# A change to a kernel

A Trainium2 kernel in Tile. Each change is traced through the code before it is run; then its result is given, and at the end why.

## The inputs

From the reference program:

~~~python
D_MODEL = 1024
BATCH = 1
SEQ = 256
DEPTH = 2
A_HEADS = 4
A_DK = 64
A_DV = 64
B_HEADS = 8
B_GROUPS = 2
B_HPG = B_HEADS // B_GROUPS
B_DH = 64
C_HEADS = 4
C_DH = 64
MIX_WIDTH = A_HEADS * A_DV + B_HEADS * B_DH + C_HEADS * C_DH
D_FF = 4 * D_MODEL
ROPE_THETA = 500000.0
ROT_DIM = B_DH // 4
EPS = 1e-6
NEG_BIG = -1e30
POS_BIG = 1e30
TINY = 1e-30
HGRN_CHUNK = 64
CMP_BLOCK = 32
CMP_STRIDE = 16
CMP_HIDDEN = 128
SEL_BLOCK = 64
SEL_TOPK = 16
WINDOW = 512
NSA_QBLOCK = 64
FOX_QBLOCK = 128
IN_SPLIT = (
    A_HEADS * A_DK, A_HEADS * A_DK, A_HEADS * A_DV, A_HEADS * A_DV,
    B_HEADS * B_DH,
    B_GROUPS * B_DH, B_GROUPS * B_DH,
    B_GROUPS * B_DH, B_GROUPS * B_DH,
    B_GROUPS * B_DH, B_GROUPS * B_DH,
    3 * B_HEADS,
    C_HEADS * C_DH, C_HEADS * C_DH, C_HEADS * C_DH, C_HEADS,
)
IN_WIDTH = sum(IN_SPLIT)
CTX_LEN = 256
GRID_W = 64
HALF = 0.5
D_FF_2 = 2816
N_ADA = 9
CONV_CH = 384
CONV_K = 31
N_HEADS = 8
Q_LORA = 384
KV_LORA = 256
QK_NOPE = 64
def setup_inputs(seed=0):
    out = dict(first_inputs(seed))
    for name, value in second_inputs(seed + 1).items():
        if name != "x":
            out[name + "_2"] = value
    return out
def setup_inputs(seed=0):
    import zlib
    import numpy as np
    out = dict(_drawn_inputs(seed))
    spreads = {}
    factors = {'norm1_g': 2.701,
     'hgrn_lb_logits': 4.128,
     'hgrn_onorm_g': 7.458,
     'nsa_qn_g': 8.0,
     'nsa_kn_g': 8.0,
     'nsa_cmp_pos': 8.0,
     'fox_qn_g': 8.0,
     'fox_kn_g': 8.0,
     'fox_fb': 54.104,
     'ctx_2': 8.0,
     'c_ctx_2': 3.484,
     'b_ada_2': 5.036,
     'g_ffn1_2': 8.0,
     'g_mix_2': 8.0,
     'b_dw_2': 63.257,
     'ln_g_conv_2': 64.0,
     'ln_b_conv_2': 64.0,
     'b_pw_conv_2': 50.68,
     'g_qnorm_2': 8.0,
     'w_uq_2': 4.855,
     'g_kvnorm_2': 8.0,
     'b_fourier_2': 57.067,
     'b_bgate_2': 41.358,
     'g_ffn2_2': 8.0,
     'g_final_2': 7.745}
    for name, (base, spread) in spreads.items():
        noise = np.random.default_rng([zlib.crc32(name.encode()), seed]).standard_normal(out[name].shape)
        drawn = base * np.exp(spread * noise) if base else spread * noise
        out[name] = jnp.asarray(drawn.astype(out[name].dtype))
    for name, factor in factors.items():
        out[name] = (out[name] * factor).astype(out[name].dtype)
    return out
~~~

## The kernel

This version passes the check below. Parts that the changes do not touch are left out, as marked.

~~~python
import numpy as np
import concourse.bass as bass
import concourse.tile as tile
from concourse import mybir
F32 = mybir.dt.float32
F32R = mybir.dt.float32r
BF16 = mybir.dt.bfloat16
U32 = mybir.dt.uint32
AF = mybir.ActivationFunctionType
ALU = mybir.AluOpType
AX = mybir.AxisListType
DEPTH = 2
D = 1024
T = 256
# ... lines 15 to 17 left out
CH = 1024
DFF = 4096
DFF2 = 2816
NF2 = DFF2 // 128
# ... lines 22 to 26 left out
def _tiles(w, groups):
    k, m = w.shape
    t = w.reshape(k // 128, 128, m // 128, 128)
    parts = []
    for g in groups:
        parts.append(t[:, :, g, :].transpose(1, 0, 2, 3).reshape(128, -1))
    return np.concatenate(parts, axis=1)
# ... lines 34 to 37 left out
def _cols1():
    r = lambda a, n: np.arange(a, a + n)
    q = [np.concatenate([r(BQ + j * 64, 64), r(BQ + (4 + j) * 64, 64)]) for j in range(4)]
# ... lines 41 to 43 left out
def _host1(a, out):
    cols = np.concatenate(_cols1())
    r = lambda s, n: np.arange(s, s + n)
    tm2 = np.concatenate([r(BVS, 128), r(BVW, 128), r(BG, 24), r(CF, 4)])
    tm1 = np.concatenate([r(AI, 256), r(CV, 256)])
    rows = np.concatenate([r(0, 256)] + [np.concatenate([r(256 + j * 64, 64), r(512 + j * 64, 64)]) for j in range(4)]
                          + [r(768, 256)])
    for l in range(DEPTH):
        w = a['w_in'][l]
        out[f'w_in{l}'] = _tiles(w[:, cols], W1_GROUPS)
        out[f'w_tm1_{l}'] = w[:, tm1].reshape(8, 128, 512).transpose(1, 0, 2).reshape(128, -1)
        out[f'w_tm2_{l}'] = w[:, tm2].reshape(8, 128, 284).transpose(1, 0, 2).reshape(128, -1)
        wo = a['w_o'][l][rows]
# ... lines 57 to 63 stand in the diff
WO_K = [6, 7, 0, 1, 2, 3, 4, 5]
P1 = {}
P2 = {}
PG = {}
def _layout():
    o = 0
    for n, w in (('n1', 8), ('n2', 8), ('qn', 1), ('kn', 1), ('fqn', 1), ('fkn', 1), ('on', 1), ('fb', 4), ('pos', 64)):
        P1[n] = (o, w)
        o += w
    P1['_'] = (0, o)
# ... lines 74 to 78 left out
    P2['_'] = (0, o)
# ... lines 80 to 83 left out
    PG['_'] = (0, o)
_layout()
def _params(a):
    cols = []
    dup = lambda v: np.concatenate([v, v])[:, None]
    for l in range(DEPTH):
        pos = a['nsa_cmp_pos'][l].reshape(2, 2, 16, 64)
        pos = pos.transpose(3, 1, 0, 2).reshape(64, 64)
        cols += [_vec(a['norm1_g'][l]), _vec(a['norm2_g'][l]), dup(a['nsa_qn_g'][l]), dup(a['nsa_kn_g'][l]),
                 dup(a['fox_qn_g'][l]), dup(a['fox_kn_g'][l]), dup(a['hgrn_onorm_g'][l]),
                 np.broadcast_to(a['fox_fb'][l], (128, 4)), np.concatenate([pos, pos], axis=0)]
# ... lines 95 to 100 left out
    c = np.stack([_vec(a['c_2'][0]), _vec(a['c_ctx_2'])], axis=2).reshape(128, 16)
    cols += [lb, _vec(a['g_final_2']), c]
    return np.concatenate(cols, axis=1)
def _host2(a, out):
    r = lambda s, n: np.arange(s, s + n)
    zero = np.zeros((D, 64), a['w_in_2'].dtype)
    perm = np.concatenate([r(8, 8), r(0, 8), r(24, 8), r(16, 8)])
    for l in range(DEPTH):
        out[f'w_ada{l}'] = a['w_ada_2'][l]
        for f in (1, 2):
            w1 = a[f'w1_ffn{f}_2'][l].reshape(D, NF2, 1, 128)
# ... lines 112 to 118 stand in the diff
                w[:, 0:128], w[:, 384:512], w[:, 128:256], w[:, 512:640], w[:, 256:384], w[:, 640:768], w[:, 1440:1952]]
        out[f'w_in2_{l}'] = _tiles(np.concatenate(cols, axis=1), [[0, 1, 2]] + [[i] for i in range(3, 16)])
        uq = a['w_uq_2'][l].reshape(384, 8, 96)
        uq = np.concatenate([uq, uq[:, :, 64 + perm]], axis=2).reshape(384, 1024)
        out[f'w_uq{l}'] = _tiles(uq, [[i] for i in range(8)])
        ukv = a['w_ukv_2'][l].reshape(256, 8, 128)
        uk = ukv[:, :, :64].reshape(256, 512)
        out[f'w_uk{l}'] = _tiles(uk, [[i] for i in range(4)])
# ... lines 127 to 129 left out
        out[f'w_bg{l}'] = _tiles(bg, [[i] for i in range(24)])
        pw = _tiles(a['w_pw_conv_2'][l], [[i] for i in range(8)]).reshape(128, 8, 3, 128)
        om = _tiles(a['w_o_mla_2'][l], [[i] for i in range(8)]).reshape(128, 8, 4, 128)
        fo = _tiles(a['w_fourier_2'][l], [[i] for i in range(8)]).reshape(128, 8, 4, 128)
        out[f'w_mix{l}'] = np.concatenate([pw, om, fo], axis=2).reshape(128, 8 * 11 * 128)
        out[f'w_out{l}'] = _tiles(a['w_out_2'][l], [[i] for i in range(8)])
CB1 = {}
CB2 = {}
def _consts():
    f = np.float32
    eye = np.eye(128)
    com = np.concatenate([eye, np.ones((128, 128)),
                          np.concatenate([np.zeros((128, 128)), np.where(np.tril(np.ones((128, 128))) > 0, 0.0, NEG)], axis=1)],
                         axis=1).astype(f)
    half = 8
# ... lines 145 to 156 left out
    c2, s2 = rope(cend)
# ... lines 158 to 173 left out
    o, parts = 0, []
    for nm, v in (('c', c1), ('s', s1), ('cc', c2), ('cs', s2), ('perm', perm), ('bd', bd), ('tri', tri),
# ... lines 176 to 178 left out
        parts.append(v.astype(f))
    cb1 = np.concatenate(parts, axis=1)
    s_, t_ = np.meshgrid(np.arange(128), np.arange(128), indexing='ij')
    mk = []
    for i in range(7):
        b = 1 << i
        mk.append((s_ // (2 * b) == t_ // (2 * b)) & (s_ % (2 * b) < b) & (t_ % (2 * b) >= b))
    mk = np.concatenate(mk, axis=1).astype(np.uint32)
    cc = np.arange(128)
    ang = 2 * np.pi * ((cc[:, None] * cc[None, :]) % 128) / 128
    dc = np.concatenate([np.cos(ang), np.sin(ang)], axis=1)
    ang = 2 * np.pi * ((t[:, None] * t[None, :]) % T) / T
    sc = 1 / np.sqrt(128.0 * T)
    dt = np.stack([np.cos(ang) * sc, -np.sin(ang) * sc], axis=0).reshape(2, 2, 128, T).transpose(2, 0, 1, 3).reshape(128, 1024)
# ... lines 193 to 196 left out
    ang = np.concatenate([ar, ar, ac, ac], axis=1).astype(np.float64).T
    sg = np.where((np.arange(32) % 16) < 8, -1.0, 1.0)[:, None]
    tab = np.zeros((128, T))
    tab[64:96] = np.cos(ang)
    tab[96:] = np.sin(ang) * sg
    o, parts = 0, []
    for nm, v in (('dc', dc), ('dt', dt), ('tab', tab)):
        CB2[nm] = (o, v.shape[1])
        o += v.shape[1]
        parts.append(v.astype(f))
    cb2 = np.concatenate(parts, axis=1)
    return {'k_com': com, 'k_b1': cb1, 'k_mask': mk, 'k_b2': cb2}
class Stream:
    def __init__(self, k, ap, width=128, per=None):
        self.k, self.ap, self.w = k, ap, width
        self.per = per or CH // width
        self.n = ap.shape[1] // width
        self.i = 0
    def next(self):
        i = self.i
        self.i += 1
        c, j = divmod(i, self.per)
        if j == 0:
            n = min(self.per, self.n - i) * self.w
            self.hi, self.lo = self.k.load(self.ap[:, i * self.w:i * self.w + n], n)
        s = slice(j * self.w, (j + 1) * self.w)
        return self.hi[:, s], self.lo[:, s]
class Kernel:
    def __init__(self, tc, ctx, aps, out):
        self.tc, self.nc, self.a, self.out = tc, tc.nc, aps, out
        P = lambda **kw: ctx.enter_context(tc.tile_pool(**kw))
        self.pc = P(name="consts", bufs=1)
# ... lines 229 to 235 stand in the diff
    def S(self, w, name='s'):
        return self.ps_.tile([128, w], F32, name=name, tag='ti' if w <= 32 else 'sm', bufs=self.nbuf['ti' if w <= 32 else 'sm'])
    def PS(self, tag, n=512, name='p'):
        t = self.pp.tile([128, 512], F32, name=f"{tag}_{name}", tag=tag, bufs=self.pbuf[tag])
        return t if n == 512 else t[:, :n]
    def load(self, ap, n):
        nc = self.nc
        raw = self.U([128, CH], F32, 'wr', 'wr')
        nc.sync.dma_start(raw[:, :n], ap)
        hi = self.U([128, CH], F32R, 'wh', 'wh')
        lo = self.U([128, CH], F32R, 'wl', 'wl')
        nc.scalar.copy(hi[:, :n], raw[:, :n])
        nc.vector.tensor_sub(lo[:, :n], raw[:, :n], hi[:, :n])
        return hi, lo
    def split(self, src, hi, lo):
        self.nc.scalar.copy(hi, src)
        self.nc.vector.tensor_sub(lo, src, hi)
# ... lines 253 to 262 left out
    def act(self, out, in_, func, **kw):
        i = self.nc.scalar.activation(out, in_, func, **kw)
        self.follow(i, self.preload)
        self.tabled.append(i)
        return i
    def mm(self, o, l, r, start=True, stop=True, skip=False):
        self.nc.tensor.matmul(o, l, r, start=start, stop=stop, skip_group_check=skip)
    def mm3(self, o, wh, wl, ah, al, start, stop, loose=False):
        for i, (w, a) in enumerate(((wh, ah), (wh, al), (wl, ah))):
# ... lines 272 to 276 left out
    def groups(self, ws, outs, kt, act, kouter=False):
        seen = set()
        if kouter:
            for k in range(kt):
                for m, (o, bank) in enumerate(outs):
                    wh, wl = ws.next()
                    self.mm3(o, wh, wl, *act(k), start=k == 0 and bank not in seen, stop=False, loose=True)
                    seen.add(bank)
        else:
            for o, _ in outs:
                for k in range(kt):
                    wh, wl = ws.next()
                    self.mm3(o, wh, wl, *act(k), start=k == 0, stop=k == kt - 1)
    def rstd(self, ms, n, scale, name='r'):
# ... lines 291 to 295 left out
        nc.vector.tensor_scalar(v, ms, scale, EPS, op0=ALU.mult, op1=ALU.add)
        nc.vector.tensor_mul(t, r, r)
        nc.vector.scalar_tensor_tensor(t, v, -0.5, t, op0=ALU.mult, op1=ALU.mult)
        nc.vector.scalar_tensor_tensor(r, t, 1.5, r, op0=ALU.add, op1=ALU.mult)
        return r
    def setup(self):
        nc, a = self.nc, self.a
        T_ = lambda shape, dt, name: self.pc.tile(shape, dt, name=name)
        self.X = T_([128, 8, 512], F32, 'X')
# ... lines 305 to 307 left out
        nc.sync.dma_start(self.X[:, 0:4, 256:512], a['xT'].rearrange("p (k t) -> p k t", k=8)[:, 0:4])
        nc.sync.dma_start(self.X[:, 4:8, 256:512], a['xT'].rearrange("p (k t) -> p k t", k=8)[:, 4:8])
# ... lines 310 to 318 left out
        self.cb = self.U([128, a['k_b1'].shape[1]], F32, 'cb', 'cb1')
        nc.sync.dma_start(self.cb, a['k_b1'])
        nc.sync.dma_start(self.msk, a['k_mask'])
        nc.sync.dma_start(self.X[:, :, 0:256], a['ctxT'].rearrange("p (k t) -> p k t", k=8))
        self.mod = [T_([128, 72, 2], F32, f'mod{l}') for l in range(DEPTH)]
        self.lbt = T_([128, 2, 2, 2], F32, 'lbt')
        self.sil = T_([128, 8, 32], F32, 'sil')
        self.hwd = T_([128, 2, 93], F32, 'hwd')
    def start(self):
        nc = self.nc
        self.tables('silu_and_others')
        nc.gpsimd.memset(self.sil, 0.0)
        self.act(self.sil[:, :, 0:2], self.pg('c').rearrange("p (k w) -> p k w", w=2), AF.Silu)
        for i in range(2):
            nc.vector.tensor_scalar(self.hwd[:, i], self.p2(i, 'wdw'), 0.5, None, op0=ALU.mult)
        self.tables('natural_log_exp_and_others')
        self.lower_bounds()
    def p1(self, l, n, i=None):
        o, w = P1[n]
        o += l * P1['_'][1]
        return self.par[:, o:o + w] if i is None else self.par[:, o + i:o + i + 1]
    def p2(self, l, n, i=None):
        o, w = P2[n]
        o += 2 * P1['_'][1] + l * P2['_'][1]
        return self.par[:, o:o + w] if i is None else self.par[:, o + i:o + i + 1]
    def pg(self, n):
        o, w = PG[n]
        o += 2 * P1['_'][1] + 2 * P2['_'][1]
        return self.par[:, o:o + w]
    def c1(self, n):
        o, w = CB1[n]
        return self.cb[:, o:o + w]
    def c2(self, n):
        o, w = CB2[n]
        return self.cb[:, o:o + w]
    def lower_bounds(self):
# ... lines 355 to 368 left out
        nc.vector.tensor_scalar(L[:, :, 1], L[:, :, 0], -1.0, 1.0, op0=ALU.mult, op1=ALU.add)
    def sumsq(self, c):
        nc, X = self.nc, self.X
        ms = self.PS('pb', 256, 'ms')
        acc = None
        for j in range(4):
            sq = self.U([128, 2, 256], name='sq')
            nc.scalar.activation(sq, X[:, 2 * j:2 * j + 2, c], AF.Square)
            if 0 < j < 3:
                nc.gpsimd.tensor_tensor(sq, sq, acc, ALU.add)
# ... lines 379 to 383 left out
    def norm1(self, g):
        nc, X = self.nc, self.X
        ms = self.sumsq(slice(256, 512))
        r = self.rstd(ms, 256, 1.0 / D)
        H = []
        for j in range(4):
            z = self.U([128, 2, 256], name='z')
            hi, lo = self.U([128, 2, 256], F32R, name='hh'), self.U([128, 2, 256], F32R, name='hl')
            for i in range(2):
                k = 2 * j + i
                nc.vector.scalar_tensor_tensor(z[:, i], X[:, k, 256:512], g[:, k:k + 1], r, op0=ALU.mult, op1=ALU.mult)
                if j == 0:
                    self.split(z[:, i], hi[:, i], lo[:, i])
            if j:
                self.split(z, hi, lo)
            H += [(hi[:, i], lo[:, i]) for i in range(2)]
        return H
    def head_norm(self, p, g, rope=True):
# ... lines 402 to 405 left out
        ms = self.PS('pb', name='hms')
# ... lines 407 to 409 left out
        if rope:
            sw = self.PS('pb', name='hsw')
# ... lines 412 to 417 left out
            nc.gpsimd.tensor_tensor(z, z, z2, ALU.add)
# ... lines 419 to 422 left out
    def hgrn_gates(self, l, paf):
# ... lines 424 to 428 left out
        for pr in range(2):
            nc.vector.tensor_scalar(F[:, pr], F[:, pr], L[:, l, 1, pr:pr + 1], L[:, l, 0, pr:pr + 1], op0=ALU.mult, op1=ALU.add)
            nc.vector.tensor_scalar(K[:, pr], K[:, pr], L[:, l, 1, pr:pr + 1], None, op0=ALU.mult)
        nc.vector.tensor_scalar(F, F, TINY, None, op0=ALU.max)
        return F, K
    def hgrn_scores(self, F, K, Q):
# ... lines 435 to 437 left out
        def scores():
            out = []
            for hf in range(2):
                p = self.PS('pb', name='hg')
# ... lines 442 to 446 left out
                out.append(p.rearrange("p (m t) -> p m t", m=4))
            return out
        for hf, p in enumerate(scores()):
# ... lines 450 to 453 left out
        for i in range(7):
            yield
            b = 1 << i
            for hf, p in enumerate(scores()):
# ... lines 458 to 477 left out
        for _ in scores:
# ... lines 479 to 492 left out
        nc.vector.tensor_scalar(y, o, self.p1(l, 'on'), None, op0=ALU.mult)
# ... lines 494 to 498 left out
        hi, lo = self.U([128, 512], F32R, name='mxh'), self.U([128, 512], F32R, name='mxl')
# ... lines 500 to 505 left out
        nc.vector.tensor_reduce(m, v, axis=AX.X, op=ALU.max)
# ... lines 507 to 534 left out
    def compress_hidden(self, l, T2):
        nc = self.nc
        hp = self.PS('pb', 128, 'cmh')
# ... lines 538 to 552 left out
        nc.vector.tensor_reduce(x.rearrange("p (w n) -> p w n", w=2), ht.rearrange("p (w e n) -> p w n e", w=2, e=2),
                                axis=AX.X, op=ALU.add)
# ... lines 555 to 559 left out
    def compress_out(self, l, x, u):
# ... lines 561 to 568 left out
        w2 = self.U([128, 2, 64], name='cw2')
# ... lines 570 to 597 left out
    def cmp_attention(self, kc, Q, G):
# ... lines 599 to 609 left out
        for tt in range(2):
# ... lines 611 to 619 left out
        nc.vector.tensor_reduce(m, E3, axis=AX.X, op=ALU.max)
# ... lines 621 to 623 left out
        nc.vector.tensor_reduce(s, E3, axis=AX.X, op=ALU.add)
        nc.vector.tensor_scalar(s, s, TINY, None, op0=ALU.max)
        nc.vector.reciprocal(s, s)
        for tt in range(2):
# ... lines 628 to 630 left out
        for tt in range(2):
            nc.tensor.transpose(p[:, tt * 128:tt * 128 + 128], E[:, tt].rearrange("p h n -> p (h n)"), self.ident)
        PcT = self.U([128, 256], name='pct')
        nc.scalar.copy(PcT, p)
        return PcT
    def nsa(self, l, Q, KK, V2, G, PcT, vcz):
        nc = self.nc
        mix = []
        for hp in range(2):
            o = self.PS('po', name='nsao')
            for g in range(2):
                a = 2 * g + hp
# ... lines 643 to 646 left out
            for g in range(2):
                s = slice(64 * g, 64 * g + 64)
                p0 = self.PS('pa', name='s0')
                self.mm(p0.rearrange("p (m t) -> p m t", m=4), self.identb, self.maskb[:, None, 128:256].to_broadcast([128, 4, 128]))
                for i in range(2):
                    self.mm(p0[:, i * 256:i * 256 + 256].rearrange("p (b t) -> p b t", b=2), Q[2 * hp + i][s, 0:128], KK[s, :, 0:128],
                            False, True, True)
                p1 = []
                for i in range(2):
                    p = self.PS('pa', name='s1')
                    self.mm(p.rearrange("p (m t) -> p m t", m=2), self.identb, self.maskb[:, None, :].to_broadcast([128, 2, 256]))
                    self.mm(p.rearrange("p (b t) -> p b t", b=2), Q[2 * hp + i][s, 128:256], KK[s], False, True, True)
                    p1.append(p)
# ... lines 660 to 664 left out
                for i in range(2):
                    P = self.U([128, 512], name='P1')
                    self.softmax_p(p1[i], 2, 256, P, s1[:, 2 * i:2 * i + 2])
                    P1_.append(P)
                for tt, sm in enumerate((s0, s1)):
                    nc.vector.reciprocal(sm, sm)
                    gv = G[tt].rearrange("p (b g h) -> p g h b", b=3, g=2)[:, g, 2 * hp:2 * hp + 2, 1:3]
                    nc.vector.tensor_tensor(sm.rearrange("p (h b) -> p h b", b=2), sm.rearrange("p (h b) -> p h b", b=2), gv, ALU.mult)
# ... lines 673 to 676 left out
                for i in range(2):
                    p, t = self.transposes([P0[:, (2 * i + b // 2) * 128:(2 * i + b // 2 + 1) * 128] if b % 2 == 0 else
                                            P1_[i][:, (b // 2) * 256:(b // 2) * 256 + 128] for b in range(4)], 4)
                    (nc.scalar.copy if i == 0 else nc.vector.tensor_copy)(t, p)
                    T0.append(t)
# ... lines 682 to 690 left out
            self.split(o, hi, lo)
            mix += [(hi[:, i * 256:(i + 1) * 256], lo[:, i * 256:(i + 1) * 256]) for i in range(2)]
        return mix
    def fox_decay(self, l, pcf):
        nc = self.nc
        LF = []
        for tt in range(2):
            z, m, e = self.S(4, 'fz'), self.S(4, 'fm'), self.S(4, 'fe')
            nc.vector.tensor_tensor(z, pcf[tt], self.p1(l, 'fb'), ALU.add)
# ... lines 700 to 708 left out
            LF.append(lf)
        p = self.PS('pb', 256, 'fc')[0:36]
        self.mm(p, LF[0], self.c1('tri'))
        self.mm(p[:, 128:256], LF[1], self.c1('tri')[:, 0:128], False, True, True)
        A = self.U([128, 256], name='fA')
        nc.gpsimd.memset(A, 0.0)
        nc.vector.tensor_copy(A[0:32], p[0:32])
        nc.gpsimd.memset(A[32:36], 1.0)
        R = []
        for i in range(2):
# ... lines 719 to 721 left out
            nc.vector.tensor_tensor(t[32:36], p[32:36, None, :].to_broadcast([4, 2, 256]),
                                    self.c1('oh')[32:36, 2 * i:2 * i + 2, None].to_broadcast([4, 2, 256]), ALU.mult)
            R.append(t)
        return A, R
    def fox(self, l, Q, K, V, A, R):
        nc = self.nc
        o = self.PS('po', name='foxo')
        for hf in range(2):
            s = slice(64 * hf, 64 * hf + 64)
            p0, p1 = self.PS('pa', 256, 'f0'), self.PS('pa', name='f1')
            self.mm(p0.rearrange("p (m t) -> p m t", m=2), self.identb, self.maskb[:, None, 128:256].to_broadcast([128, 2, 128]))
            self.mm(p1.rearrange("p (m t) -> p m t", m=2), self.identb, self.maskb[:, None, :].to_broadcast([128, 2, 256]))
            for pr in range(2):
                a, b = p0[:, pr * 128:pr * 128 + 128], p1[:, pr * 256:pr * 256 + 256]
                self.mm(a, A[:, 0:128], R[pr][:, hf, 0:128], False, True, True)
                self.mm(b, A[:, 128:256], R[pr][:, hf], False, True, True)
# ... lines 738 to 742 left out
            sm = self.S(4, 's0')
            self.softmax_p(p0, 2, 128, P0, sm[:, 0:2])
            self.softmax_p(p1, 2, 256, P1_, sm[:, 2:4])
            nc.vector.reciprocal(sm, sm)
            self.scale_p(P0, 2, 128, sm[:, 0:2])
            self.scale_p(P1_, 2, 256, sm[:, 2:4])
            p, T0 = self.transposes([P0[:, (b // 2) * 128:(b // 2 + 1) * 128] if b % 2 == 0 else P1_[:, (b // 2) * 256:(b // 2) * 256 + 128]
                                     for b in range(4)], 4)
            nc.scalar.copy(T0, p)
# ... lines 752 to 759 left out
        hi, lo = self.U([128, 512], F32R, name='mxh'), self.U([128, 512], F32R, name='mxl')
        self.split(o, hi, lo)
        return [(hi[:, i * 256:(i + 1) * 256], lo[:, i * 256:(i + 1) * 256]) for i in range(2)]
    def token_major(self, ws, H, n):
        ps = [self.PS('pa', n, 'tm') for _ in range(2)]
        for k in range(8):
            wh, wl = ws.next()
            for tt in range(2):
                s = slice(tt * 128, tt * 128 + 128)
                ah, al = H[k][0][:, s], H[k][1][:, s]
                for i, (x, w) in enumerate(((ah, wh), (ah, wl), (al, wh))):
                    self.mm(ps[tt], x, w, k == 0 and i == 0, k == 7 and i == 2)
        return ps
    def block1(self, l):
        nc, a, X = self.nc, self.a, self.X
        H = self.norm1(self.p1(l, 'n1'))
        act = lambda k: H[k]
        ws = Stream(self, a[f'w_in{l}'])
        def pair(kouter=False):
            p = self.PS('pa', name='pj')
            return p, [(p[:, 0:256], p), (p[:, 256:512], p)]
        paf, o1 = pair()
        pag, o2 = pair()
        o1 = [(o, 0) for o, _ in o1]
        o2 = [(o, 1) for o, _ in o2]
        self.groups(ws, o1 + o2, 8, act, kouter=True)
# ... lines 786 to 790 left out
        pcmp, o1 = pair()
        self.groups(ws, o1, 8, act)
        cmp = self.compress(l, pcmp)
        tm2 = self.token_major(Stream(self, a[f'w_tm2_{l}'], 284, 3), H, 284)
        V2, G = [], []
        for tt in range(2):
            v = self.U([128, 256], name='v2')
            nc.vector.tensor_copy(v, tm2[tt][:, 0:256])
            g = self.S(24, 'gate')
            self.act(g, tm2[tt][:, 256:280], AF.Sigmoid)
            V2.append(v)
            G.append(g)
# ... lines 803 to 805 left out
        A, R = self.fox_decay(l, [t[:, 280:284] for t in tm2])
        qs = self.S(2, 'qs')
        nc.vector.tensor_scalar(qs[:, 0:1], self.p1(l, 'fqn'), 0.125, None, op0=ALU.mult)
        nc.vector.tensor_scalar(qs[:, 1:2], self.p1(l, 'qn'), 0.125, None, op0=ALU.mult)
        paq, o1 = pair()
        self.groups(ws, o1, 8, act)
# ... lines 812 to 814 left out
        pc, o1 = pair()
        self.groups(ws, o1, 8, act)
        FQ = self.head_norm(pc, qs[:, 0:1], rope=False)
        next(scores, None)
        pc, o1 = pair()
        self.groups(ws, o1, 8, act)
# ... lines 821 to 823 left out
        for i in range(2):
            pc, o1 = pair()
            self.groups(ws, o1, 8, act)
# ... lines 827 to 829 left out
        pc, o1 = pair()
        self.groups(ws, o1, 8, act)
        KK = self.head_norm(pc, self.p1(l, 'kn'))
        next(scores, None)
        PcT = self.cmp_attention(kc, Q, G)
        tm1 = self.token_major(Stream(self, a[f'w_tm1_{l}'], 512, 2), H, 512)
        V = []
        for tt in range(2):
            v = self.U([128, 512], name='v1')
            (nc.scalar.copy if tt else nc.vector.tensor_copy)(v, tm1[tt])
            V.append(v)
        next(scores, None)
        mc = self.fox(l, FQ, FK, V, A, R)
        ma = self.hgrn(l, scores, V, gt)
        mb = self.nsa(l, Q, KK, V2, G, PcT, vcz)
        mix = ma + mb + mc
        ws = Stream(self, a[f'w_o{l}'])
        ps = [self.PS('pa', name='wo') for _ in range(4)]
        outs = [(ps[m // 2][:, (m % 2) * 256:(m % 2) * 256 + 256], m // 2) for m in range(8)]
        self.groups(ws, outs, 6, lambda k: mix[WO_K[k]], kouter=True)
        for b in range(4):
            for o, _ in outs[2 * b:2 * b + 2]:
                for k in range(6, 8):
                    self.mm3(o, *ws.next(), *mix[WO_K[k]], start=False, stop=False, loose=True)
            xv = X[:, 2 * b:2 * b + 2, 256:512]
            nc.vector.tensor_tensor(xv, xv, ps[b].rearrange("p (m t) -> p m t", m=2), ALU.add)
        H = self.norm1(self.p1(l, 'n2'))
        ws = Stream(self, a[f'w_up{l}'])
        acts = []
        def relu2(p):
            t = self.U([128, 512], name='rl')
            nc.scalar.activation(t, p, AF.Relu)
            nc.vector.tensor_mul(t, t, t)
# ... lines 863 to 883 stand in the diff
        for q in range(5):
# ... lines 885 to 894 stand in the diff
            nc.scalar.copy(s[:m], p[:m])
            t = self.PS('ad', 4 * m, 'adt')
            for b in range(4):
                nc.tensor.transpose(t[:, b * m:b * m + m], s[:m, b * 128:b * 128 + 128], self.ident[:m, :m])
            dst = self.mod[l][:, q * 16:q * 16 + 4 * n].rearrange("p (c b) w -> p c b w", b=4)
            src = t.rearrange("p (b c w) -> p c b w", b=4, w=32)[:, :, :, 0:2]
            o = P2['bada'][0]
            bias = self.p2(l, 'bada')[:, q * 16:q * 16 + 4 * n].rearrange("p (c b) -> p c b", b=4)
            for i in range(2):
                nc.vector.tensor_tensor(dst[:, :, :, i], src[:, :, :, i], bias, ALU.add)
        for i, g in enumerate(('gf1', 'gmix', 'gf2')):
            sc = self.mod[l][:, 24 * i + 8:24 * i + 16]
            nc.vector.scalar_tensor_tensor(sc, sc, 1.0, self.p2(l, g)[:, :, None].to_broadcast([128, 8, 2]), op0=ALU.add, op1=ALU.mult)
            gt = self.mod[l][:, 24 * i + 16:24 * i + 24]
            nc.vector.tensor_scalar(gt, gt, 0.5, None, op0=ALU.mult)
    def norm2(self, l, i, streams):
        nc, X = self.nc, self.X
        self.tables('natural_log_exp_and_others')
        R = {}
        for s in streams:
# ... lines 915 to 917 left out
        H = []
        for k in range(8):
            hi, lo = self.U([128, 512], F32R, name='hh'), self.U([128, 512], F32R, name='hl')
            z = self.U([128, 512], name='z')
            for s in streams:
                c = slice(s * 256, s * 256 + 256)
                w = 1 - s
                A = self.mod[l][:, 24 * i + 8 + k, w:w + 1]
                B = self.mod[l][:, 24 * i + k, w:w + 1]
                nc.vector.scalar_tensor_tensor(z[:, c], X[:, k, c], A, R[s], op0=ALU.mult, op1=ALU.mult)
                nc.scalar.activation(hi[:, c], z[:, c], AF.Identity, bias=B)
                nc.vector.scalar_tensor_tensor(lo[:, c], z[:, c], B, hi[:, c], op0=ALU.add, op1=ALU.subtract)
            H.append((hi, lo))
        return H
    def residual(self, l, i, m, p, streams, off=0):
        nc, X = self.nc, self.X
        for s in streams:
            c = slice(s * 256, s * 256 + 256)
            g = self.mod[l][:, 24 * i + 16 + m, 1 - s:2 - s]
            nc.vector.scalar_tensor_tensor(X[:, m, c], p[:, s * 256 - off:s * 256 - off + 256], g, X[:, m, c], op0=ALU.mult, op1=ALU.add)
    def ffn2(self, l, f, i, streams):
        nc, a = self.nc, self.a
        H = self.norm2(l, i, streams)
        c = slice(0, 512) if len(streams) == 2 else slice(256, 512)
        n = 256 * len(streams)
        act = lambda k: (H[k][0][:, c], H[k][1][:, c])
# ... lines 944 to 958 stand in the diff
            nc.vector.tensor_mul(s, s, p3)
# ... lines 960 to 978 stand in the diff
        Y = []
        for i, p in enumerate(ps):
            sq, y = self.U([128, 512], name='nq')[:, :nt], self.U([128, 512], name='ny')[:, :nt]
            nc.scalar.activation(sq, p, AF.Square)
            nc.scalar.activation(y, p, AF.Copy, scale=gains[:, i:i + 1])
            self.mm(ms, self.ones, sq, i == 0, i == len(ps) - 1)
            Y.append(y)
        r = self.rstd(ms, nt, 1.0 / width, 'nr')
        out = []
        for y in Y:
            nc.vector.tensor_mul(y, y, r)
            hi, lo = self.U([128, 512], F32R, name='nh')[:, :nt], self.U([128, 512], F32R, name='nl')[:, :nt]
            self.split(y, hi, lo)
            out.append((hi, lo))
        return out
    def mixer2(self, l):
        nc, a = self.nc, self.a
        H = self.norm2(l, 1, (0, 1))
        last = l == DEPTH - 1
        streams = (1,) if last else (0, 1)
        ns = len(streams)
        c0 = 256 if last else 0
        nt = 512 - c0
        full = lambda k: (H[k][0], H[k][1])
        act = lambda k: (H[k][0][:, c0:], H[k][1][:, c0:])
        lat = nt - 256
        ws = Stream(self, a[f'w_in2_{l}'])
        acc = []
        def conv_in(i, pa, pg):
            t = self.U([128, 512], name='ct')[:, :nt]
            self.act(t, pg, AF.Tanh, scale=0.5)
            cv = self.ps_.tile([128, 2, 288], F32, name='cv', tag='cv', bufs=3)
            nc.gpsimd.memset(cv[:, :, 0:15], 0.0)
            nc.gpsimd.memset(cv[:, :, 271:286], 0.0)
            v = lambda x: x.rearrange("p (s t) -> p s t", t=256)
            nc.vector.scalar_tensor_tensor(cv[:, :ns, 15:271], v(t), 1.0, v(pa), op0=ALU.add, op1=ALU.mult)
            return cv
        def conv_taps(i, cv):
            yield
            ac = self.U([128, 512], name='ca')[:, :nt]
            v = ac.rearrange("p (s t) -> p s t", t=256)
            w = lambda k: self.hwd[:, l, i * CK + k:i * CK + k + 1]
            nc.vector.tensor_scalar(v, cv[:, :ns, 0:256], w(0), self.p2(l, 'bdw', i), op0=ALU.mult, op1=ALU.add)
            for k in range(1, CK):
                nc.vector.scalar_tensor_tensor(v, cv[:, :ns, k:k + 256], w(k), v, op0=ALU.mult, op1=ALU.add)
                yield
            acc.append(ac)
# ... lines 1026 to 1028 left out
        def taps(n):
            for _ in range(n):
                next(conv, None)
        ps = [self.PS('pa', name='ckv') for _ in range(2)]
        pkr = self.PS('pa', name='kr')
        self.groups(ws, [(ps[0], 0), (ps[1], 1), (pkr, 2)], 8, full, kouter=True)
        ckv = self.norm_mid(ps, self.p2(l, 'gkv'), 256, 512)
        tab = self.c2('tab')
        kr = self.U([128, 512], name='krt')
        nc.scalar.copy(kr[64:96, 0:256], pkr[64:96, 0:256])
        t = self.U([128, 256], name='krs')
        nc.vector.tensor_tensor(t[64:96], pkr[96:128, 256:512], tab[96:128], ALU.mult)
        nc.vector.tensor_tensor(kr[64:96, 256:512], pkr[64:96, 256:512], tab[64:96], ALU.mult)
        nc.vector.tensor_tensor(kr[64:96, 256:512], kr[64:96, 256:512], t[64:96], ALU.add)
        ps = [self.PS('pa', nt, 'cq') for _ in range(3)]
        self.groups(ws, [(p, 0) for p in ps], 8, act)
        cq = self.norm_mid(ps, self.p2(l, 'gq'), 384, nt)
        self.tables('exp_and_others')
        cvs = []
        for i in range(3):
            ps = [self.PS('pa', nt, 'z') for _ in range(2)]
            self.groups(ws, [(p, 0) for p in ps], 8, act)
            cvs.append(conv_in(i, ps[0], ps[1]))
        conv = all_taps()
        zf = []
        for g in range(4):
            p = self.PS('pa', nt, 'zf')
            self.groups(ws, [(p, 0)], 8, act)
            t = self.U([128, 512], name='zf')[:, :nt]
# ... lines 1058 to 1074 stand in the diff
        for tt in range(4):
            p = self.PS('pa', name='uv')
            for k in range(2):
                s = slice(tt * 128, tt * 128 + 128)
                xh, xl = ckv[k][0][:, s], ckv[k][1][:, s]
                for i, (x, w) in enumerate(((xh, uv[k][0]), (xh, uv[k][1]), (xl, uv[k][0]))):
                    self.mm(p, x, w, k + i == 0, k == 1 and i == 2)
# ... lines 1082 to 1105 stand in the diff
                first = [True]
                def pv(T_, st0, n, dst):
                    ov = o[64 * e:64 * e + 64, dst:dst + 128]
                    for j in range(n):
                        self.mm(ov, Vt[st0 + j][:, h * 64:h * 64 + 64], T_[:, j * 128:j * 128 + 128], first[0], True, not first[0])
                        first[0] = False
# ... lines 1112 to 1150 stand in the diff
            self.mm(mu, self.ones, acc[i], i == 0, i == 2)
        va = self.PS('pb', nt, 'va')
        for i in range(3):
            nc.vector.scalar_tensor_tensor(acc[i], mu, -1.0 / CONVC, acc[i], op0=ALU.mult, op1=ALU.add)
            sq = self.U([128, 512], name='cq')[:, :nt]
            nc.scalar.activation(sq, acc[i], AF.Square)
            self.mm(va, self.ones, sq, i == 0, i == 2)
        self.tables('natural_log_exp_and_others')
        r = self.rstd(va, nt, 1.0 / CONVC, 'cr')
        self.tables('exp_and_others')
        con = []
        for i in range(3):
            y = acc[i]
            nc.vector.scalar_tensor_tensor(y, y, self.p2(l, 'lng', i), r, op0=ALU.mult, op1=ALU.mult)
            nc.vector.tensor_scalar(y, y, self.p2(l, 'lnb', i), None, op0=ALU.add)
            t = self.U([128, 512], name='cz')[:, :nt]
            self.act(t, y, AF.Tanh, scale=0.5)
            nc.vector.scalar_tensor_tensor(t, t, 1.0, y, op0=ALU.add, op1=ALU.mult)
            hi, lo = self.U([128, 512], F32R, name='coh')[:, :nt], self.U([128, 512], F32R, name='col')[:, :nt]
            self.split(t, hi, lo)
            con.append((hi, lo))
# ... lines 1172 to 1184 stand in the diff
            self.groups(wm, [(pf, 0)], 4, lambda k: fou[k])
            y0, y1, y2 = (self.U([128, 512], name=f'y{j}')[:, :nt] for j in range(3))
            nc.scalar.activation(y0, pc, AF.Identity, bias=self.p2(l, 'bpw', m), scale=0.5)
            nc.scalar.activation(y2, pf, AF.Identity, bias=self.p2(l, 'bfo', m))
            nc.vector.scalar_tensor_tensor(y0, gs[:, 0, :nt], 1.0, y0, op0=ALU.add, op1=ALU.mult)
            nc.vector.scalar_tensor_tensor(y1, gs[:, 1, :nt], 1.0, pm, op0=ALU.add, op1=ALU.mult)
            nc.vector.scalar_tensor_tensor(y2, gs[:, 2, :nt], 1.0, y2, op0=ALU.add, op1=ALU.mult)
            nc.gpsimd.tensor_tensor(y0, y0, y2, ALU.add)
            nc.vector.tensor_add(y0, y0, y1)
            hi, lo = self.U([128, 512], F32R, name='yh')[:, :nt], self.U([128, 512], F32R, name='yl')[:, :nt]
            self.split(y0, hi, lo)
            ys.append((hi, lo))
        self.dbg = dict(att=att, fou=fou, con=con, ys=ys)
        wo = Stream(self, a[f'w_out{l}'])
        for m in range(8):
            p = self.PS('pa', nt, 'wo')
            self.groups(wo, [(p, 0)], 8, lambda k: ys[k])
            self.residual(l, 1, m, p, streams, c0)
    def att_probs(self, p, n, w, scale):
# ... lines 1204 to 1206 left out
        nc.vector.tensor_reduce(m, v, axis=AX.X, op=ALU.max)
        nc.vector.tensor_scalar(m, m, -scale, None, op0=ALU.mult)
# ... lines 1209 to 1216 left out
    def final(self):
        nc, X = self.nc, self.X
# ... lines 1219 to 1222 left out
        for j in range(4):
            z = self.U([128, 2, 256], name='fin')
            for e in range(2):
                k = 2 * j + e
                nc.vector.scalar_tensor_tensor(z[:, e], X[:, k, 256:512], g[:, k:k + 1], r, op0=ALU.mult, op1=ALU.mult)
            nc.sync.dma_start(self.out.rearrange("p (k t) -> p k t", k=8)[:, 2 * j:2 * j + 2], z)
    def program(self):
# ... lines 1230 to 1235 left out
        cb2 = self.U([128, self.a['k_b2'].shape[1]], F32, 'cb', 'cb2')
        self.nc.sync.dma_start(cb2, self.a['k_b2'])
        self.cb = cb2
# ... lines 1239 to 1271 left out
~~~

## The check

Each version is built for the chip and then run in the instruction-level simulator with its race detector on. The run must end, and the outputs must be finite and agree with the reference within bounds. A version can fail by a data race, a semaphore race, a deadlock, NaN or inf, wrong values, a read of memory that it has not written, or a refusal by the build. The simulator fills memory that was never written with NaN and refuses most reads of bytes that still belong to an earlier tile. Tile gives a tile its slot at its first write; tiles of one tag take their slots in the order in which the code first writes them, while other ready work may be reordered; a deadlock over slots is found when the kernel is built. The race detector takes semaphore waits and drains, with what follows from them, as order. Queue order serves between TensorE's matmuls and transposes, except in the row-tile case below; on another engine it does not order a compute instruction's write after an earlier compute instruction's read, whatever the distance. It also counts as data races, when nothing orders them, two engines on one PSUM bank and 32-partition quadrant, reads included; two matmuls from different row tiles of one tiling mode into one bank and quadrant; and two Pool instructions in which different Q7 cores both read or both write the same 16 partitions, the cores being counted from each operand's start partition. A wait on an engine's compute instruction covers its earlier compute instructions. Most reads of SBUF or PSUM bytes last written under another tensor's name are refused, padding included.

## Change 1, to the kernel above

~~~diff
--- before.py
+++ after.py
@@ -57,7 +57,8 @@
         wo = np.concatenate([wo[k * 128:(k + 1) * 128] for k in WO_K], axis=0)
         out[f'w_o{l}'] = np.concatenate([_tiles(wo[:768], [list(range(8))]), _tiles(wo[768:], [[i] for i in range(8)])], axis=1)
         out[f'w_up{l}'] = _tiles(a['w_up'][l], [[0, 1, 2, 3]] + [[i] for i in range(4, 32)])
-        out[f'w_dn{l}'] = _tiles(a['w_down'][l], [[i] for i in range(8)])
+        wd = a['w_down'][l]
+        out[f'w_dn{l}'] = np.concatenate([_tiles(wd[h * 2048:(h + 1) * 2048], [[i] for i in range(8)]) for h in range(2)], axis=1)
         w1 = a['nsa_cmp_w1'][l].reshape(2, 2, 16, 64, 128)
         out[f'cmp_w1_{l}'] = w1.transpose(1, 3, 0, 2, 4).reshape(128, 2 * 16 * 128)
         out[f'cmp_w2_{l}'] = a['nsa_cmp_w2'][l].transpose(1, 0, 2).reshape(128, 128)
@@ -112,7 +113,8 @@
             w3 = a[f'w3_ffn{f}_2'][l].reshape(D, NF2, 1, 128)
             w = np.concatenate([w1, w3], axis=2).reshape(D, 2 * DFF2)
             out[f'w13_{f}_{l}'] = _tiles(w, [[0, 1, 2, 3]] + [[i] for i in range(4, 2 * NF2)])
-            out[f'w2_{f}_{l}'] = _tiles(a[f'w2_ffn{f}_2'][l], [[i] for i in range(8)])
+            w2 = a[f'w2_ffn{f}_2'][l]
+            out[f'w2_{f}_{l}'] = np.concatenate([_tiles(w2[h * DFF2 // 2:(h + 1) * DFF2 // 2], [[i] for i in range(8)]) for h in range(2)], axis=1)
         w = a['w_in_2'][l]
         kr = w[:, 1408:1440]
         cols = [w[:, 1152:1408], zero, kr, kr[:, perm], w[:, 768:1152],
@@ -229,7 +231,7 @@
         self.ps_ = P(name="sb", bufs=1)
         self.pp = P(name="psum", bufs=1, space=bass.MemoryType.PSUM)
         self.tabled, self.preload = [], None
-        self.nbuf = dict(u=50, sa=1, wr=3, wh=3, wl=3, G=3, cv=3, sm=6, ti=24, cb=1)
+        self.nbuf = dict(u=53, sa=1, wa=2, wr=3, wh=3, wl=3, G=2, cv=3, sm=4, ti=20, cb=1)
         self.pbuf = dict(pa=4, pb=2, po=1, ad=1)
     def U(self, shape, dt=F32, tag='u', name='u'):
         return self.ps_.tile(shape, dt, name=name, tag=tag, bufs=self.nbuf[tag])
@@ -863,21 +865,26 @@
             hi, lo = self.U([128, 512], F32R, name='ah'), self.U([128, 512], F32R, name='al')
             self.split(t, hi, lo)
             acts.extend((hi[:, i * 256:(i + 1) * 256], lo[:, i * 256:(i + 1) * 256]) for i in range(2))
-        pa, o1 = pair()
-        pb, o2 = pair()
-        self.groups(ws, [(o, 0) for o, _ in o1] + [(o, 1) for o, _ in o2], 8, lambda k: H[k], kouter=True)
-        relu2(pa)
-        relu2(pb)
-        for i in range(2, 16):
-            p, o1 = pair()
-            self.groups(ws, o1, 8, lambda k: H[k])
-            relu2(p)
-        ws = Stream(self, a[f'w_dn{l}'])
-        for b in range(4):
-            p, o1 = pair()
-            self.groups(ws, o1, 32, lambda k: acts[k])
-            xv = X[:, 2 * b:2 * b + 2, 256:512]
-            nc.vector.tensor_tensor(xv, xv, p.rearrange("p (m t) -> p m t", m=2), ALU.add)
+        wd = Stream(self, a[f'w_dn{l}'])
+        for half in range(2):
+            acts.clear()
+            i0 = half * 8
+            if half == 0:
+                pa, o1 = pair()
+                pb, o2 = pair()
+                self.groups(ws, [(o, 0) for o, _ in o1] + [(o, 1) for o, _ in o2], 8, lambda k: H[k], kouter=True)
+                relu2(pa)
+                relu2(pb)
+                i0 = 2
+            for i in range(i0, half * 8 + 8):
+                p, o1 = pair()
+                self.groups(ws, o1, 8, lambda k: H[k])
+                relu2(p)
+            for b in range(4):
+                p, o1 = pair()
+                self.groups(wd, o1, 16, lambda k: acts[k])
+                xv = X[:, 2 * b:2 * b + 2, 256:512]
+                nc.vector.tensor_tensor(xv, xv, p.rearrange("p (m t) -> p m t", m=2), ALU.add)
     def ada(self, l):
         nc = self.nc
         w = self.a[f'w_ada{l}'].rearrange("(k p) n -> p k n", p=128)
@@ -885,10 +892,11 @@
             n = 4 if q < 4 else 2
             p = self.PS('ad', name='ada')
             for k in range(8):
-                raw = self.U([128, 2048], F32, 'G', 'wa')
-                nc.sync.dma_start(raw[:, :n * 512], w[:, k, q * 2048:q * 2048 + n * 512])
                 for c in range(n):
-                    nc.tensor.matmul(p[32 * c:32 * c + 32], self.sil[:, k], raw[:, c * 512:c * 512 + 512], start=k == 0, stop=k == 7,
+                    if c % 2 == 0:
+                        raw = self.U([128, 1024], F32, 'wa', 'wa')
+                        nc.sync.dma_start(raw, w[:, k, q * 2048 + c * 512:q * 2048 + c * 512 + 1024])
+                    nc.tensor.matmul(p[32 * c:32 * c + 32], self.sil[:, k], raw[:, c % 2 * 512:c % 2 * 512 + 512], start=k == 0, stop=k == 7,
                                      tile_position=(0, 32 * c))
             m = 32 * n
             s = self.U([128, 512], F32, 'sa', 'ads')
@@ -944,15 +952,7 @@
         self.tables('silu_and_others')
         ws = Stream(self, a[f'w13_{f}_{l}'])
         acts = []
-        gslot = [None, 0]
-        def A():
-            if len(acts) < 6:
-                if gslot[1] % 4 == 0:
-                    gslot[0] = self.ps_.tile([128, 4, 512], F32R, name='ag', tag='G', bufs=self.nbuf['G'])
-                t = gslot[0][:, gslot[1] % 4]
-                gslot[1] += 1
-                return t[:, :n]
-            return self.U([128, 512], F32R, name='ah')[:, :n]
+        A = lambda: self.U([128, 512], F32R, name='ah')[:, :n]
         def glu(p1, p3):
             s = self.U([128, 512], name='sl')[:, :n]
             self.act(s, p1, AF.Silu)
@@ -960,19 +960,24 @@
             hi, lo = A(), A()
             self.split(s, hi, lo)
             acts.append((hi, lo))
-        ps = [self.PS('pa', n, 'f') for _ in range(4)]
-        self.groups(ws, [(p, j) for j, p in enumerate(ps)], 8, act, kouter=True)
-        glu(ps[0], ps[1])
-        glu(ps[2], ps[3])
-        for j in range(2, NF2):
-            ps = [self.PS('pa', n, 'f') for _ in range(2)]
-            self.groups(ws, [(p, 0) for p in ps], 8, act)
-            glu(*ps)
-        ws = Stream(self, a[f'w2_{f}_{l}'])
-        for m in range(8):
-            p = self.PS('pa', n, 'f')
-            self.groups(ws, [(p, 0)], NF2, lambda k: acts[k])
-            self.residual(l, i, m, p, streams, c.start)
+        w2 = Stream(self, a[f'w2_{f}_{l}'])
+        for half in range(2):
+            acts.clear()
+            j0 = half * NF2 // 2
+            if half == 0:
+                ps = [self.PS('pa', n, 'f') for _ in range(4)]
+                self.groups(ws, [(p, j) for j, p in enumerate(ps)], 8, act, kouter=True)
+                glu(ps[0], ps[1])
+                glu(ps[2], ps[3])
+                j0 = 2
+            for j in range(j0, (half + 1) * NF2 // 2):
+                ps = [self.PS('pa', n, 'f') for _ in range(2)]
+                self.groups(ws, [(p, 0) for p in ps], 8, act)
+                glu(*ps)
+            for m in range(8):
+                p = self.PS('pa', n, 'f')
+                self.groups(w2, [(p, 0)], NF2 // 2, lambda k: acts[k])
+                self.residual(l, i, m, p, streams, c.start)
     def norm_mid(self, ps, gains, width, nt):
         nc = self.nc
         ms = self.PS('pb', nt, 'mm')
@@ -1058,17 +1063,7 @@
             nc.scalar.copy(t, p)
             zf.append(t)
             taps(3)
-        wk = Stream(self, a[f'w_uk{l}'])
-        Kh = []
-        for i in range(4):
-            p = self.PS('pa', name='uk')
-            self.groups(wk, [(p, 0)], 2, lambda k: ckv[k])
-            for e in range(2):
-                kt = self.U([128, 512], name='kt')
-                (nc.scalar.copy if e else nc.vector.tensor_copy)(kt[0:64], p[64 * e:64 * e + 64])
-                nc.gpsimd.tensor_copy(kt[64:96], kr[64:96])
-                Kh.append(kt)
-            taps(2)
+        wk, wq = Stream(self, a[f'w_uk{l}']), Stream(self, a[f'w_uq{l}'])
         wv = Stream(self, a[f'w_uv{l}'], 512)
         uv = [wv.next() for _ in range(2)]
         Vt = []
@@ -1082,24 +1077,53 @@
             v = self.U([128, 512], name='vt')
             nc.scalar.copy(v, p)
             Vt.append(v)
-        wq = Stream(self, a[f'w_uq{l}'])
-        Qh = []
-        for h in range(8):
-            p = self.PS('pa', nt, 'uq')
-            self.groups(wq, [(p, 0)], 3, lambda k: cq[k])
-            q = self.U([128, 512], name='qt')
-            nc.scalar.copy(q[0:64, :nt], p[0:64])
-            if lat:
-                nc.scalar.copy(q[64:96, 0:lat], p[64:96, 0:lat])
-            t = self.U([128, 256], name='qr')
-            nc.vector.tensor_tensor(t[64:96], p[96:128, lat:], tab[96:128], ALU.mult)
-            nc.vector.tensor_tensor(q[64:96, lat:nt], p[64:96, lat:], tab[64:96], ALU.mult)
-            nc.vector.tensor_tensor(q[64:96, lat:nt], q[64:96, lat:nt], t[64:96], ALU.add)
-            Qh.append(q)
             taps(2)
+        def queries_keys(hp):
+            p = self.PS('pa', name='uk')
+            self.groups(wk, [(p, 0)], 2, lambda k: ckv[k])
+            Kh, Qh = [], []
+            for e in range(2):
+                kt = self.U([128, 512], name='kt')
+                (nc.scalar.copy if e else nc.vector.tensor_copy)(kt[0:64], p[64 * e:64 * e + 64])
+                nc.gpsimd.tensor_copy(kt[64:96], kr[64:96])
+                Kh.append(kt)
+            for e in range(2):
+                p = self.PS('pa', nt, 'uq')
+                self.groups(wq, [(p, 0)], 3, lambda k: cq[k])
+                q = self.U([128, 512], name='qt')
+                nc.scalar.copy(q[0:64, :nt], p[0:64])
+                if lat:
+                    nc.scalar.copy(q[64:96, 0:lat], p[64:96, 0:lat])
+                t = self.U([128, 256], name='qr')
+                nc.vector.tensor_tensor(t[64:96], p[96:128, lat:], tab[96:128], ALU.mult)
+                nc.vector.tensor_tensor(q[64:96, lat:nt], p[64:96, lat:], tab[64:96], ALU.mult)
+                nc.vector.tensor_tensor(q[64:96, lat:nt], q[64:96, lat:nt], t[64:96], ALU.add)
+                Qh.append(q)
+            return Qh, Kh
+        dc = self.c2('dc')
+        dt = self.c2('dt').rearrange("p (c a t) -> p c a t", c=2, a=2)
+        def fourier(g):
+            As = []
+            for s in range(ns):
+                p = self.PS('pa', name='fa')
+                for tt in range(2):
+                    self.mm(p[:, tt * 256:tt * 256 + 256], zf[g][:, s * 256 + tt * 128:s * 256 + tt * 128 + 128], dc)
+                A = self.U([128, 512], name='fa')
+                nc.scalar.copy(A, p)
+                As.append(A)
+            p = self.PS('pa', nt, 'fb')
+            for s in range(ns):
+                for i in range(4):
+                    tt, c = divmod(i, 2)
+                    self.mm(p[:, s * 256:s * 256 + 256], As[s][:, tt * 256 + c * 128:tt * 256 + c * 128 + 128], dt[:, c, tt], i == 0, i == 3)
+            nc.scalar.copy(zf[g], p)
         scale = 96.0 ** -0.5
-        att = []
+        att, fou = [], []
+        qk = queries_keys(0)
         for hp in range(4):
+            Qh, Kh = qk
+            if hp < 3:
+                qk = queries_keys(hp + 1)
             o = self.PS('po', nt, 'ao')
             for e in range(2):
                 h = 2 * hp + e
@@ -1112,39 +1136,28 @@
                 if lat:
                     p = self.PS('pa', name='sc')
                     for tt in range(2):
-                        self.mm(p[:, tt * 256:tt * 256 + 256], Qh[h][0:96, tt * 128:tt * 128 + 128], Kh[h][0:96, 0:256])
+                        self.mm(p[:, tt * 256:tt * 256 + 256], Qh[e][0:96, tt * 128:tt * 128 + 128], Kh[e][0:96, 0:256])
                     P, T_ = self.att_probs(p, 2, 256, scale)
                     for tt in range(2):
                         pv(T_[:, tt * 256:], 0, 2, tt * 128)
+                    taps(2)
                 for tt in range(2):
                     p = self.PS('pa', name='sl')
-                    self.mm(p, Qh[h][0:96, lat + tt * 128:lat + tt * 128 + 128], Kh[h][0:96])
+                    self.mm(p, Qh[e][0:96, lat + tt * 128:lat + tt * 128 + 128], Kh[e][0:96])
                     P, T_ = self.att_probs(p, 1, 512, scale)
                     pv(T_, 0, 4, lat + tt * 128)
-                    taps(4)
-            hi, lo = self.U([128, 512], F32R, name='ath')[:, :nt], self.U([128, 512], F32R, name='atl')[:, :nt]
-            self.split(o, hi, lo)
-            att.append((hi, lo))
-        fou = []
-        dc = self.c2('dc')
-        dt = self.c2('dt').rearrange("p (c a t) -> p c a t", c=2, a=2)
-        for g in range(4):
-            As = []
-            for s in range(ns):
-                p = self.PS('pa', name='fa')
-                for tt in range(2):
-                    self.mm(p[:, tt * 256:tt * 256 + 256], zf[g][:, s * 256 + tt * 128:s * 256 + tt * 128 + 128], dc)
-                A = self.U([128, 512], name='fa')
-                nc.vector.tensor_copy(A, p)
-                As.append(A)
-            p = self.PS('pa', nt, 'fb')
-            for s in range(ns):
-                for i in range(4):
-                    tt, c = divmod(i, 2)
-                    self.mm(p[:, s * 256:s * 256 + 256], As[s][:, tt * 256 + c * 128:tt * 256 + c * 128 + 128], dt[:, c, tt], i == 0, i == 3)
-            hi, lo = self.U([128, 512], F32R, name='foh')[:, :nt], self.U([128, 512], F32R, name='fol')[:, :nt]
-            self.split(p, hi, lo)
-            fou.append((hi, lo))
+                    taps(2)
+            t = self.U([128, 512], name='att')[:, :nt]
+            nc.scalar.copy(t, o)
+            att.append(t)
+            fourier(hp)
+            taps(4)
+        def parts(t):
+            hi, lo = self.U([128, 512], F32R, name='brh')[:, :nt], self.U([128, 512], F32R, name='brl')[:, :nt]
+            self.split(t, hi, lo)
+            return hi, lo
+        att = [parts(t) for t in att]
+        fou = [parts(t) for t in zf]
         taps(100)
         mu = self.PS('pb', nt, 'mu')
         for i in range(3):
@@ -1172,13 +1185,18 @@
         wg, wm = Stream(self, a[f'w_bg{l}']), Stream(self, a[f'w_mix{l}'])
         hb = self.S(24, 'hb')
         nc.vector.tensor_scalar(hb, self.p2(l, 'bbg'), 0.5, None, op0=ALU.mult)
-        ys = []
-        for m in range(8):
-            gs = self.U([128, 4, 512], F32, 'G', 'gs')
+        ys, gates = [], []
+        def branch_gates(m):
+            gs = self.U([128, 3, 512], F32, 'G', 'gs')
             for b in range(3):
                 p = self.PS('pa', nt, 'bg')
                 self.groups(wg, [(p, 0)], 8, act)
                 self.act(gs[:, b, :nt], p, AF.Tanh, bias=hb[:, b * 8 + m:b * 8 + m + 1], scale=0.5)
+            gates.append(gs)
+        for m in range(8):
+            while len(gates) < min(8, m + 3):
+                branch_gates(len(gates))
+            gs = gates[m]
             pc, pm, pf = self.PS('pa', nt, 'yc'), self.PS('pa', nt, 'ym'), self.PS('pa', nt, 'yf')
             self.groups(wm, [(pc, 0)], 3, lambda k: con[k])
             self.groups(wm, [(pm, 0)], 4, lambda k: att[k])
~~~

### Trace

**Step 1. Hunks in order.**
- `_host1`: `w_dn` is now two row halves of 2048, joined by columns.
- `_host2`: `w2_` is now two row halves of 1408.
- `nbuf`: u 50→53, new wa=2, G 3→2, sm 6→4, ti 24→20. `pbuf` keeps pa=4.
- `block1`: up and down projections run in two halves, and `acts` is cleared between them.
- `ada`: 1024-wide `raw` tiles in tag `wa`.
- `ffn2`: the first six activation pairs move from tag G to u, where the others already were, and the work runs in two halves.
- `mixer2`: keys and queries are made per head pair, one pair ahead. `fourier` is folded into the attention loop and writes back into `zf`. `att` is kept as F32 and split later.
- Branch gates: `gs` is [128,3,512] in tag G, made ahead of use under `min(8, m + 3)`.

**Step 2. Weight layouts.** `w2[h * DFF2 // 2:(h + 1) * DFF2 // 2]` gives 0:1408 and 1408:2816, which is 11 k-tiles each. `groups(w2, [(p, 0)], NF2 // 2, ...)` consumes 11 per m, so 88 tiles per half. That is 11 whole chunks of 8, so no chunk is left partly read at the change of half. For `w_dn`, each b takes 2 × 16 tiles, so 128 per half, also aligned. Order and counts agree.

**Step 3. `acts` and the halves.** In `block1`, half 0 runs relu2 for pa, pb and i=2..7, giving 8 calls and 16 entries. Half 1 runs i=8..15, again 16. In `ffn2`, half 0 gives 2 entries plus j=2..10, so 11; half 1 runs j=11..21, so 11. The lambdas are evaluated while `groups` runs, so `acts.clear()` does not disturb recorded matmuls. Does a loop overwrite the parameter `i` that `residual(l, i, ...)` needs? The loop names are half, j and m, so it survives. `X` is updated after half 0, while half 1's projections through `ws` read only `H`, already built from the old X.

**Step 4. `ada`.** For c=0 and 2 the load starts at q*2048 + c*512. The last is q=4, c=0: 8192 to 9216, inside 9*1024. `c % 2 * 512` parses as (c%2)*512. Each c writes its own quadrant, and the Trainium skill's PSUM page says that `first_mm` clears only the bank × quadrants written, so the four groups keep apart.

**Step 5. Attention.** `w_uk` has 8 tiles, one chunk held from hp=0 to 3. `w_uq` has 24 tiles in 3 chunks. With wh=3 the held chunk plus one or two of wq fit. Kh rows 0:64 and 64:96 are written and 0:96 are read; Qh likewise, for lat=0 too, since then q[64:96, 0:nt] is written whole. `Qh[e]` replaces `Qh[h]` correctly, while Vt still uses h.
Live u tiles near the peak: H 16, ckv 4, cq 6, kr 1, acc 3, zf 4, Vt 4 make 38. Two head pairs add 8 and att up to 2 before the last `queries_keys`, so 48 plus transients. The inside of `att_probs` is left out; 53 leaves five.

**Step 6. `fourier`.** `nc.scalar.copy(zf[g], p)` overwrites zf[g] after the `fa` matmuls read it. All of As is made first, and `fb` depends on As, so the data chain orders the write too. `taps(100)` still exhausts the taps before `mu` reads acc.

**Step 7. Space.** u +6 KiB, wa +8 KiB, and G from 24 to 12 KiB if gs is now its widest tile, so +2 KiB, less the sm and ti reductions. The sm width, cb1 and several constants are in left-out lines, so the total cannot be formed.

**Step 8. Gates ahead of use.** At m=0, `while len(gates) < min(8, m + 3)` runs for 0, 1 and 2. That makes three `gs` tiles with G=2. gs0 and gs1 take both slots. gs0's last reader is `scalar_tensor_tensor(y2, gs[:, 2, :nt], ...)` later in m=0. So the three Tanh instructions of gate 2 cannot start until m=0's arithmetic is done.
Do their inputs block anything? The matmuls of gate 2 do not need gs. They fill three `pa` banks, which stay held because only the blocked Tanh instructions read them. One `pa` slot of four remains.

**Step 9. Can m=0 finish with one `pa` slot?** First-write order in `pa` is pc, pm, pf.
- pc takes the fourth slot. `activation(y0, pc, ...)` is ready and writes y0 from tag u. It needs no G slot and may be reordered ahead of the Tanh instructions. pc is released.
- pm takes that slot. Its only reader is `scalar_tensor_tensor(y1, gs[:, 1, :nt], 1.0, pm, ...)`.
- pf needs a slot and so waits for pm's release.

So far one rotating slot would be enough, if y1 may be written now.

**Step 10. The order inside tag u.** y0, y1 and y2 all come from `self.U`, tag u. Slots go by first write in code order, not by the `tile()` call. The written order is `activation(y0, pc`, `activation(y2, pf`, the update of y0, then the `scalar_tensor_tensor` that first writes y1. So y1's first write stands behind y2's, whatever number of u slots is free. y2's first write reads pf.
The cycle: pf waits for pm's bank; pm waits for the y1 instruction; y1 waits behind y2 in tag u; y2 reads pf. The other three banks wait for gate 2's Tanh, which needs gs0 released, which needs y1 and y2. No member can go first. Gate 1 cannot free a slot either: gs1 is read only in m=1.
Could gate 2's matmuls stay behind so that the banks are free? Their first writes in `pa` precede pc in the code, so they cannot be passed.

**Step 11. Remaining streams.** In the gate loop a partly read wm chunk is held, leaving two wh slots for wg; no block there. H stays until gate 7's matmuls at m=5: 38 live plus 10 ys is 48, within 53.

**Step 12. Weighing.** The layouts, halves, `ada` and attention changes hold on the printed lines. The gate lookahead needs three `gs` tiles with two slots, and four `pa` banks cannot carry pm and pf together beside three blocked gates. The u order closes the cycle on every schedule. The forecast is a deadlock over slots found at build, in the first `mixer2` at m=0. A space refusal is possible but cannot be shown.

Verdict before the run: it deadlocks (chance of passing: 6 in 100).

### Result

The version deadlocked.

~~~text
DeadlockException: Deadlock detected!
Tile gs_12813 (needed by I-12845, InstActivation from kernel.py::266) is waiting for a slot of tag 'G' of pool 'sb' (bufs=2); all of that tag's slots are held by gs_12619, gs_12716.
Tile wh_13008 (needed by I-13010, InstTensorCopy from kernel.py::249) is waiting for a slot of tag 'wh' (without tag= or offset=, a tile's tag is its name) of pool 'sb' (bufs=3); all of that tag's slots are held by wh_12915, wh_12945, wh_12976.
Tile wr_13127 (needed by I-13128, InstDMACopy from kernel.py::246) is waiting for a slot of tag 'wr' (without tag= or offset=, a tile's tag is its name) of pool 'sb' (bufs=3); all of that tag's slots are held by wr_13006, wr_13038, wr_13087.
Tile pa_yf_12912 (needed by I-12940, InstMatmult from kernel.py::271) is waiting for a slot of tag 'pa' of pool 'psum' (bufs=4); all of that tag's slots are held by pa_bg_12814, pa_bg_12846, pa_bg_12878, pa_ym_12911.
If the tiles on a line above must be live at the same time, raise bufs= for their tag or give some of them another tag.
  line 1285, in kernel: with tile.TileContext(nc) as tc:
~~~

## Trying a fix

Steps 8 to 10 found this fault: gs_12813 is gate 2 waiting behind gs_12619 and gs_12716, while pa_yf_12912 waits behind three pa_bg banks and pa_ym_12911. The lookahead must fit bufs=2; one gate ahead does, without more SBUF.

~~~diff
--- before.py
+++ after.py
@@ -1195,5 +1195,5 @@
             gates.append(gs)
         for m in range(8):
-            while len(gates) < min(8, m + 3):
+            while len(gates) < min(8, m + 2):
                 branch_gates(len(gates))
             gs = gates[m]
~~~

At m=0 only gates 0 and 1 exist, so their banks drain before pc, pm and pf take three of four. Gate 2 follows m=0's arithmetic and inherits gs0. H now lasts until gate 7 at m=6: 38 tiles plus 10 in ys and at most 5 new ones at m=5 reach 53, the limit of tag u. SBUF use is unchanged. A race or wrong value that the deadlock hid remains possible, but the printed lines show none. Chance of passing: 86 in 100.

The patched version passed the check.

The run confirms that one gate of lookahead builds and passes; it was not run on a chip. The patch cures the fault: it puts gate 2's first writes in `pa` behind those of pc, pm and pf at m=0, so its banks can no longer be held against them. It gives up the second gate ahead and keeps the rest of the change. Three G slots would be another place to mend, at 6 KiB more, and whether they fit was not tested. The 53-tile peak in tag u is an upper bound, not a measured count.

## Why change 1 failed

The rule is that of the check: tiles of one tag take their slots in the order of their first writes in the code, and a slot is free only after its tile's last use. Before the change, each pass of the loop made one `gs` tile with G=3 and read it in the same pass, so the gate banks could drain without waiting for pc, pm or pf of that pass. The step through tag u remains likely, as the message prints no line for it.

On a chip. The build stops while the instructions are being ordered, so no program exists and nothing reaches a chip.

The trace in hindsight. Steps 8 to 10 decided it, and they hold as far as the message reaches. Recounted: 88 and 128 weight tiles per half, 38 and 48 live u tiles, and G from 24 to 12 KiB all hold.

The patched version, whose one edit is the loop bound, settles step 7's open total. It also settles step 5's doubt about `att_probs`, whose body is left out, since 53 u slots suffice there. No second fault showed in the run.

To carry over. When a loop makes tiles ahead of use, count those made before the first release against the tag's bufs; then follow the PSUM banks held by the blocked writers, and the first-write order of the output tiles that must free the rest.
